# A change to a kernel

A Trainium2 kernel in Tile. Each change is traced through the code before it is run; then its result is given, and at the end why.

## The inputs

From the reference program:

~~~python
D_MODEL = 1024
BATCH = 1
SEQ = 256
DEPTH = 4
N_MIXERS = 3
N_MEM = 256
GRID_W = 64
HEAD_DIM = 64
ROPE_THETA = 10000.0
LN_EPS = 1e-5
RMS_EPS = 1e-6
MASK_VALUE = -1e30
FNET_GROUPS = 4
GQA_Q_HEADS = D_MODEL // HEAD_DIM
GQA_KV_HEADS = GQA_Q_HEADS // 4
Q_BLOCK = 128
DIL_PAIRS = ((128, 1), (512, 4), (2048, 16))
DIL_GROUPS = len(DIL_PAIRS)
DIL_HEADS = D_MODEL // HEAD_DIM
DIL_WIDTH = DIL_GROUPS * DIL_HEADS * HEAD_DIM
MEM_HEADS = 4
MEM_WIDTH = MEM_HEADS * HEAD_DIM
BRANCH_WIDTH = D_MODEL
INNER = BRANCH_WIDTH + MEM_WIDTH
TAIL = INNER + MEM_WIDTH
COLS_A = TAIL
COLS_B = GQA_Q_HEADS * HEAD_DIM + 2 * GQA_KV_HEADS * HEAD_DIM + TAIL
COLS_C = 3 * DIL_WIDTH + TAIL
N_LAYERS_A = (DEPTH + 2) // 3
N_LAYERS_B = (DEPTH + 1) // 3
N_LAYERS_C = DEPTH // 3
DEEPNORM_ALPHA = (2.0 * DEPTH) ** 0.25
DEEPNORM_BETA = (8.0 * DEPTH) ** -0.25
DEPTH_2 = 2
CHUNK = 128
D_MIX = D_MODEL
GMLP_HEADS = 4
GMLP_HEAD_DIM = 64
GMLP_W = GMLP_HEADS * GMLP_HEAD_DIM
SSD_HEADS = 6
def setup_inputs(seed=0):
    out = dict(first_inputs(seed))
    for name, value in second_inputs(seed + 1).items():
        if name != "x":
            out[name + "_2"] = value
    return out
def setup_inputs(seed=0):
    import zlib
    import numpy as np
    out = dict(_drawn_inputs(seed))
    spreads = {}
    factors = {'mem': 2.999,
     'w_mem_kv': 2.778,
     'q_norm_g': 8.0,
     'k_norm_g': 8.0,
     'gmlp_v_norm_g_2': 21.351,
     'gmlp_b_s_2': 8.0,
     'ssd_conv_b_2': 2.865,
     'ssd_norm_g_2': 4.023,
     'mla_q_norm_g_2': 8.0,
     'mla_kv_norm_g_2': 8.0,
     'final_norm_g_2': 22.465,
     'norm_mlp_g_2': 2.864}
    for name, (base, spread) in spreads.items():
        noise = np.random.default_rng([zlib.crc32(name.encode()), seed]).standard_normal(out[name].shape)
        drawn = base * np.exp(spread * noise) if base else spread * noise
        out[name] = __import__('jax').numpy.asarray(drawn.astype(out[name].dtype))
    for name, factor in factors.items():
        out[name] = (out[name] * factor).astype(out[name].dtype)
    return out
~~~

## The kernel

This version passes the check below. Parts that the changes do not touch are left out, as marked.

~~~python
import math
from contextlib import ExitStack
import concourse.bass as bass
import concourse.tile as tile
from concourse import mybir
from concourse.masks import make_identity
from concourse._compat import with_exitstack
F32 = mybir.dt.float32
F32R = mybir.dt.float32r
BF16 = mybir.dt.bfloat16
AF = mybir.ActivationFunctionType
ALU = mybir.AluOpType
AX = mybir.AxisListType
PSUM = bass.MemoryType.PSUM
P = 128
T = 256
D = 1024
PC = 1024
DEPTH = 4
ALPHA = (2.0 * DEPTH) ** 0.25
LN_EPS = 1e-5
RMS_EPS = 1e-6
GELU_C = 0.044715
GELU_S = math.sqrt(2.0 / math.pi)
# ... lines 25 to 36 left out
        for key, n in LAYER2:
# ... lines 38 to 46 left out
ORDER = ((0, 1, 2, 3, 8, 9, 4, 5, 6, 7), (0, 1, 2, 3, 8, 9, 4, 5, 6, 7), (8, 9, 0, 1, 2, 3, 4, 5, 6, 7))
END_ORDER = ((4, 0, 8), (3, 2, 6), (4, 4, 4), (3, 2, 6), (3, 4, 4), (3, 4, 4))
P_ORDER = (0, 1, 5, 6, 7, 2, 3, 4)
WIDTH = dict(memT=1024, wmem=1024, dftc=516, dftt=768, a=1024, b=1024, c=1024, o=1024, cq=844, ckv=1024,
             qb=576, kvb=768, xs=768, bc=1024, uv=1024, z=768, ws=512, p=1024, m1=1024, m2=1024)
def width(key):
    return WIDTH[key] if key in WIDTH else WIDTH[key[:-1]]
def used(key):
    return 512 if key.startswith("dftt") else width(key)
@with_exitstack
def kernel_body(ctx: ExitStack, tc: tile.TileContext, x_in, wall, vec, tabs, small, out, dbg=None):
    nc = tc.nc
    V, A, G, PE = nc.vector, nc.scalar, nc.gpsimd, nc.tensor
    pool = lambda name, bufs, **kw: ctx.enter_context(tc.tile_pool(name=name, bufs=bufs, **kw))
    cst = pool("cst", 1)
    scratch = pool("dram", 1, space=bass.MemoryType.DRAM).tile([T, D], F32, name="scratch")
    wp = pool("wp", 1)
    ab = pool("ab", 1)
    psum = pool("psum", 1, space=PSUM)
    def acc(shape):
        return psum.tile(shape, F32, tag="acc", name="acc", bufs=3)
    def scp(shape):
        return psum.tile(shape, F32, tag="sc", name="sc", bufs=2)
    def tpp(shape):
        return psum.tile(shape, F32, tag="tp", name="tp", bufs=2)
    def pvp(shape):
        return psum.tile(shape, F32, tag="pv", name="pv", bufs=1)
    def st(n, dt=F32):
        return ab.tile([P, n], dt, tag=f"st{n}", name=f"st{n}", bufs=8)
    def pt(shape, dt=F32):
        return ab.tile(shape, dt, tag="P", name="pt", bufs=4)
    def dump(name, ap, idx=None):
        if dbg is not None and name in dbg:
            d = dbg[name] if idx is None else dbg[name][idx]
            nc.sync.dma_start(d, ap)
# ... lines 82 to 85 left out
    NRAW, NW, AHEAD, HOLD = 4, 12, 2, 2
    def load_raw(n):
        key, _ = order[n]
        w = used(key)
        t = wp.tile([P, PC], F32, tag="raw", name="raw", bufs=NRAW)
        ins = nc.sync.dma_start(t[:, :w], wall[n][:, :w]).ins
        if key.startswith("ws"):
            G.affine_select(
                out=t[:, :w].rearrange("p (h t) -> p h t", h=4), in_=t[:, :w].rearrange("p (h t) -> p h t", h=4),
                pattern=[[0, 4], [1, P]], compare_op=ALU.is_ge, fill=0.0, base=0, channel_multiplier=-1)
        raws[n] = t
        return ins
    class Halves:
        def __init__(self, tiles, cut):
            self.tiles, self.cut = tiles, cut
        def __getitem__(self, at):
            p, c = at
            i = c.start // self.cut
            return self.tiles[i][p, c.start - i * self.cut:c.stop - i * self.cut]
    splits, late = [], dict(after=None, skip=0, n=0)
    def tail_of_chain():
        late["skip"] -= 1
        if late["skip"] < 0 and late["n"] > 0:
            late["n"] -= 1
            return tc.issue_after(late["after"])
        return ExitStack()
    def split_w(n):
        key, _ = order[n]
# ... lines 114 to 116 left out
        for c in (slice(0, cut), slice(cut, w)):
            k = c.stop - c.start
            h = wp.tile([P, PC // 2], F32R, tag="wh", name="wh", bufs=NW)
            l = wp.tile([P, PC // 2], F32R, tag="wl", name="wl", bufs=NW)
# ... lines 121 to 124 left out
            if len(splits) > HOLD:
                for i, before in zip((ih, il), splits[-1 - HOLD]):
                    tc.add_manual_dep(i, before.name, mybir.DependencyInfo(
# ... lines 128 to 132 left out
    def behind():
        return tc.issue_after(urgent[0]) if urgent[0] is not None else ExitStack()
    def W(key, i, ahead=AHEAD):
        n = where[(key, i)]
        while state["split"] <= min(n + ahead, len(order) - 1):
            while state["raw"] <= min(state["split"] + 1, len(order) - 1):
                load_raw(state["raw"])
                state["raw"] += 1
            split_w(state["split"])
            state["split"] += 1
        return wts[n]
    def split(h, l, src, scale=None, eng=None):
        if scale is None:
            A.copy(out=h, in_=src)
            return (eng or V).tensor_tensor(out=l, in0=src, in1=h.bitcast(F32), op=ALU.subtract).ins
        else:
            A.activation(out=h, in_=src, func=AF.Copy, scale=scale)
            return (eng or V).scalar_tensor_tensor(
                out=l, in0=src, scalar=scale, in1=h.bitcast(F32), op0=ALU.mult, op1=ALU.subtract).ins
    def pool_sub(out, a, b):
        G.tensor_tensor(out=out, in0=a, in1=b, op=ALU.subtract)
    def pool_add(out, a, b):
        G.tensor_tensor(out=out, in0=a, in1=b, op=ALU.add)
    done = [None]
    class Group:
        def __init__(self, out, n, bank=None):
            self.out, self.bank = out, bank if bank is not None else {}
            self.bank["n"] = self.bank.get("n", 0) + 3 * n
        def add(self, a, b):
            (ah, al), (bh, bl) = a, b
            bk = self.bank
            for s, m in ((ah, bh), (ah, bl), (al, bh)):
                i = bk["i"] = bk.get("i", 0) + 1
                done[0] = PE.matmul(out=self.out, lhsT=s, rhs=m, start=(i == 1), stop=(i == bk["n"]), skip_group_check=True).ins
    sc_read = []
    def add_pairs(pairs):
        last, before = None, sc_read[-2:]
        for ga, a0, b0, gb_, a1, b1 in pairs:
            for n in range(3):
                for gr, (ah, al), (bh, bl) in ((gb_, a1, b1), (ga, a0, b0)):
                    s, m = ((ah, bh), (ah, bl), (al, bh))[n]
                    bk = gr.bank
                    i = bk["i"] = bk.get("i", 0) + 1
                    with (tc.high_priority() if True else ExitStack()):
                        with (tc.issue_after(last) if last is not None else ExitStack()):
                            last = PE.matmul(out=gr.out, lhsT=s, rhs=m, start=(i == 1), stop=(i == bk["n"]), skip_group_check=True).ins
                    for r in before:
                        tc.add_manual_dep(last, r.name, mybir.DependencyInfo(
                            mybir.DependencyClass.Sync, mybir.DependencyReason.DATA))
                    before = []
    def hl(pair, f):
        return f(pair[0]), f(pair[1])
    END = object()
    def run(steps):
        while True:
            try:
                next(steps)
            except StopIteration as e:
                return e.value
    def weave(fill, pairs, per, depth):
        pairs, live, more = list(pairs), [], True
        while more or pairs or live:
            for _ in range(per):
                more = more and next(fill, END) is not END
            live = [g for g in live if next(g, END) is not END]
            if pairs and len(live) < depth and pairs[0][0]():
                g = pairs.pop(0)[1]()
                next(g)
                live.append(g)
    ident = cst.tile([P, P], F32, name="ident")
    make_identity(nc, ident)
    mhalf = cst.tile([P, 12], F32, name="mhalf")
    G.memset(mhalf, -0.5)
    x = cst.tile([P, 2, D], F32, name="x")
    xTh = cst.tile([P, 8, T], F32R, name="xTh")
    xTl = cst.tile([P, 8, T], F32R, name="xTl")
    for n in range(4):
        load_raw(n)
    nc.sync.dma_start(x[:, 0, :], x_in[0:P, :])
    with tc.issue_after(load_raw(4)):
        nc.sync.dma_start(x[:, 1, :], x_in[P:2 * P, :])
    state["raw"] = 5
    def bcast(dst, off, n):
        nc.sync.dma_start(dst, vec[off:off + n].partition_broadcast(P))
    normed = [None]
    def rsqrt(src, n, mul, eps, res=None):
        o = res if res is not None else st(n)
        v = st(n)
        G.tensor_scalar(out=v, in0=src, scalar1=mul, scalar2=eps, op0=ALU.mult, op1=ALU.add)
        G.tensor_tensor(out=o, in0=v, in1=mhalf[:, 0:n], op=ALU.pow)
        return o
    def transpose_x(hf, blk, src, order_):
        tp = scp([P, 4, P])
        for j in range(4):
            PE.transpose(tp[:, j, :], src[:, j * P:(j + 1) * P], ident)
        k = slice(4 * blk, 4 * blk + 4)
        if order_ == "seq":
            for j in range(4):
                f = lambda t: t[:, 4 * blk + j, hf * P:(hf + 1) * P].rearrange("p (a b c) -> p a b c", a=8, b=4, c=4)
                r = split(f(xTh), f(xTl), tp[:, j, :].rearrange("p (c b a) -> p a b c", a=8, b=4, c=4))
        else:
            c = slice(hf, T, 2) if order_ == "class" else slice(hf * P, (hf + 1) * P)
            r = split(xTh[:, k, c], xTl[:, k, c], tp)
        sc_read.append(r)
    def mm_out(dst, key, ys, npieces, by_class=False, ready=lambda i: True, n_end=0):
        gr, last = {}, npieces - 4
        keep, skip, n_late = END_ORDER[n_end]
        for hf in range(2):
            for blk in range(2):
                gr[hf, blk] = Group((tpp if hf + blk == 2 else acc)([P, 512]), npieces)
        def go(i, hf, blks=(0, 1)):
            w = W(key, i, AHEAD if i < last else 0)
            for blk in blks:
                gr[hf, blk].add(hl(ys(i), lambda t: t[:, hf::2] if by_class else t[:, hf * P:(hf + 1) * P]),
                                hl(w, lambda t: t[:, blk * 512:(blk + 1) * 512]))
        for i in range(last):
            while not ready(i):
                yield
            go(i, 0)
            go(i, 1)
            yield
        while not all(ready(i) for i in range(last, npieces)):
            yield
        for hf in range(2):
            for blk in range(2):
                for i in range(last, npieces):
                    with (tc.issue_after(first) if hf and i >= npieces - keep else ExitStack()):
                        go(i, hf, (blk,))
                mid = done[0]
                with behind():
                    dst(hf, blk, gr[hf, blk].out)
            if hf == 0:
                first = mid
                urgent[0] = normed[0]
                W(key, npieces - 1)
            else:
                late.update(after=normed[0], skip=skip, n=n_late)
            yield
        urgent[0] = None
    ssx = {}
    def square(hf, b):
        if b == 0:
            ssx[hf] = st(2)
        j = pt([P, 512])
        A.activation(out=j, in_=x[:, hf, b * 512:(b + 1) * 512], func=AF.Square, scale=1.0 / 32,
                     accum_out=ssx[hf][:, b:b + 1])
    def rms_x(hf):
        v, r = st(1), st(1)
        G.tensor_scalar(out=v, in0=ssx[hf][:, 0:1], scalar1=ssx[hf][:, 1:2], scalar2=RMS_EPS, op0=ALU.add, op1=ALU.add)
        G.tensor_tensor(out=r, in0=v, in1=mhalf[:, 0:1], op=ALU.pow)
        return r
    def norm_x(hf, g):
        r = rms_x(hf)
        for b in range(2):
            c = slice(b * 512, (b + 1) * 512)
            t = pt([P, 512])
            normed[0] = V.scalar_tensor_tensor(out=t, in0=x[:, hf, c], scalar=r, in1=g[:, c], op0=ALU.mult, op1=ALU.mult).ins
            transpose_x(hf, b, t, None)
    def load_gn(off):
        t = ab.tile([P, D], F32, tag="gn", name="gn", bufs=1)
        bcast(t, off, D)
        return t
    gn = [None]
    zero = cst.tile([P, 512], BF16, name="zero")
    G.memset(zero, 0.0)
    def keep_warm(n):
        t = scp([P, 512])
        for i in range(n):
            PE.matmul(out=t, lhsT=zero[:, 0:P], rhs=zero, start=(i == 0), stop=(i == n - 1))
    p1 = ExitStack()
    pool1 = p1.enter_context(tc.tile_pool(name="p1", bufs=1))
    def ph(shape, dt=F32R):
        return pool1.tile(shape, dt, tag="ph", name="ph", bufs=20)
    sg = pool1.tile([P, 10, T], F32, name="sg")
    mkT = [pool1.tile([P, 2, T], F32R, name=f"mkT{i}") for i in range(2)]
    mv = [pool1.tile([P, 2, T], F32R, name=f"mv{i}") for i in range(2)]
    rtab = pool1.tile([P, 2, 4, 64], F32, name="rtab")
    mask = pool1.tile([P, 2, 512], BF16, name="mask")
    def load_gb(i):
        ts = [ph([P, 512], F32) for _ in range(4)]
        for n, t in enumerate(ts):
            bcast(t, 2048 * i + 512 * n, 512)
        return ts
    bn = {}
    def stats(hf, b):
        if b == 0:
            bn[hf] = ab.tile([P, 2, 6], F32, tag="bn", name="bn", bufs=2)
        V.bn_stats(out=bn[hf][:, b, :], in_=x[:, hf, b * 512:(b + 1) * 512])
    def layer_norm(hf, gb, order_=None):
        s6 = bn[hf]
        ms = st(2)
# ... lines 324 to 358 left out
    for hf in range(2):
# ... lines 360 to 362 left out
    dump("h0", x)
    def proj_N(key, blk, hf_major=False, rows_=None):
        ps = [acc([P, 512]) for _ in range(2)]
        gr = [Group(ps[hf], 8) for hf in range(2)]
        rows_ = rows_ or (lambda t, k, hf: t[:, k, hf * P:(hf + 1) * P])
        def go(i, hf):
            w = W(key, 4 * blk + i)
            for kk in range(2):
                k = 2 * i + kk
                gr[hf].add((rows_(xTh, k, hf), rows_(xTl, k, hf)), hl(w, lambda t: t[:, kk * 512:(kk + 1) * 512]))
        for n, (i, hf) in enumerate([(i, hf) for hf in range(2) for i in range(4)] if hf_major else
                                    [(i, hf) for i in range(4) for hf in range(2)]):
            go(i, hf)
            if n % 2:
                yield
        return ps
    def proj_T(key, blk, alloc=None):
        ps = [(alloc or acc)([P, 2, T]) for _ in range(2)]
# ... lines 381 to 392 left out
    def gate(ps, c0):
        th = ab.tile([P, 2, T], F32, tag="th", name="th", bufs=2)
# ... lines 395 to 409 left out
    def pt_tiles():
        return (ab.tile([P, 512], F32R, tag="PTh", name="PTh", bufs=3),
                ab.tile([P, 512], F32R, tag="PTl", name="PTl", bufs=3))
    def transpose_bank(srcs):
        tp = tpp([P, 512])
        n = 0
        for off, s in srcs:
            PE.transpose(tp[:, off:off + P], s, ident)
            n = max(n, off + P)
        h, l = pt_tiles()
        split(h[:, :n], l[:, :n], tp[:, :n])
        return h, l
    ys = {}
    def finish_y(c):
        t = ph([P, 2, T])
        A.copy(out=t[:, 0, :], in_=sg[:, c, :])
        pool_sub(t[:, 1, :], sg[:, c, :], t[:, 0, :].bitcast(F32))
        ys[c] = t
    def finish(pv, c):
        for e in range(2):
            r = slice(64 * e, 64 * e + 64)
            if c in has_gate:
                V.scalar_tensor_tensor(out=sg[r, c, :], in0=pv[r, e, :], scalar=0.5, in1=sg[r, c, :],
                                       op0=ALU.mult, op1=ALU.mult)
            else:
                A.copy(out=sg[r, c, :], in_=pv[r, e, :])
        (has_y if c in has_gate else has_branch).add(c)
    def pair_dense(q, k, v, bias_scale, c):
# ... lines 438 to 465 left out
        finish(pv, c)
    def memory_pair(qm, i):
        rows = lambda e: slice(64 * e, 64 * e + 64)
        return pair_dense(lambda e, hf: hl(qm, lambda t: t[rows(e), i, hf * P:(hf + 1) * P]),
                          lambda e: hl(mkT, lambda t: t[rows(e), i, :]),
                          lambda kc: hl(mv, lambda t: t[:, kc, i * P:(i + 1) * P]), None, 8 + i)
    def tail(key, blk0, by_class=False):
        half = lambda hf: slice(hf, T, 2) if by_class else slice(hf * P, (hf + 1) * P)
        ps = yield from proj_N(key, blk0, True, lambda t, k, hf: t[:, k, half(hf)])
        qm = (ph([P, 2, T]), ph([P, 2, T]))
        for hf in range(2):
            t = pool1.tile([P, 512], F32, tag="tq", name="tq", bufs=2)
            th = pool1.tile([P, 256], F32, tag="tqh", name="tqh", bufs=2)
            with tc.high_priority():
                A.activation(out=t[:, 0:256], in_=ps[hf][:, 0:256], func=AF.Copy, scale=0.125)
                A.activation(out=th, in_=ps[hf][:, 256:512], func=AF.Tanh, scale=0.5)
                V.scalar_tensor_tensor(out=t[:, 256:512], in0=th, scalar=1.0, in1=ps[hf][:, 256:512], op0=ALU.add, op1=ALU.mult)
            tp = tpp([P, 4, P])
            for j in range(4):
                PE.transpose(tp[:, j, :], t[:, j * P:(j + 1) * P], ident)
            split(qm[0][:, :, half(hf)], qm[1][:, :, half(hf)], tp[:, 0:2, :])
            A.copy(out=sg[:, 8:10, half(hf)], in_=tp[:, 2:4, :])
        has_gate.update((8, 9))
        return qm
    def gates(key, blk):
        for b in range(2):
            ps = yield from proj_T(key, blk + b)
            for j in range(2):
                gate(ps[j], 4 * b + 2 * j)
    def out_and_norm(i, order_, next_order=None):
        gb = []
        def add(hf, blk, ps):
            c = slice(blk * 512, (blk + 1) * 512)
            with tc.high_priority():
                V.scalar_tensor_tensor(out=x[:, hf, c], in0=x[:, hf, c], scalar=ALPHA, in1=ps, op0=ALU.mult, op1=ALU.add)
                stats(hf, blk)
                if blk == 1:
                    layer_norm(hf, gb, next_order)
        def ready(n):
            if order_[n] not in has_y:
                return False
            if n == 5 and not gb:
                gb.extend(load_gb(i + 1))
                if next_order == "rms":
                    gn[0] = load_gn(10496)
            for c in order_[n:n + 3]:
                if c in has_y and c not in ys:
                    finish_y(c)
            return True
        ys.clear()
        yield from mm_out(add, f"o{i}", lambda n: (ys[order_[n]][:, 0, :], ys[order_[n]][:, 1, :]), 10, i == 2, ready, i)
        for t in (has_gate, has_branch, has_y):
            t.clear()
        dump(f"h{i + 1}", x)
    def layer_fourier(i):
        j = i // 3
        key = f"a{j}"
        dc = W(f"dftc{j}", 0)
        dt_ = [W(f"dftt{j}", n) for n in range(2)]
        uv = []
        mid = ph([P, 2, 2, P])
        G.memset(mid.bitcast(F32), 0.0)
        for g in range(4):
            uh, ul = ph([P, 2, 258]), ph([P, 2, 258])
            for hf in range(2):
                tp = tpp([P, 258])
                gr = Group(tp, 2)
                for kc in range(2):
                    k = 2 * g + kc
                    gr.add((xTh[:, k, hf * P:(hf + 1) * P], xTl[:, k, hf * P:(hf + 1) * P]),
                           hl(dc, lambda t: t[:, kc * 258:(kc + 1) * 258]))
                split(uh[:, hf, :], ul[:, hf, :], tp)
            for n, t in enumerate((uh, ul)):
                G.tensor_copy(out=mid[:, n, :, 32 * g:32 * g + 1], in_=t[:, :, 128:129])
            uv.append((uh, ul))
        qm = run(tail(key, 0))
        odd = [pool1.tile([P, 2, T], F32, tag="odd", name="odd", bufs=2) for _ in range(2)]
        def positions(g):
            sp = scp([P, 2, T])
            bk = {}
            for part in range(2):
# ... lines 547 to 553 left out
            o = odd[g // 2][:, g % 2, :]
            sc_read.append(V.tensor_tensor(out=o, in0=sp[:, 0, :], in1=r, op=ALU.subtract).ins)
            G.dma_start(sg[0:127, 2 * g + 1, :], o[1:128])
        def middle():
            sp = scp([P, T])
            gr = Group(sp, 2)
            for kc in range(2):
                gr.add(hl((mid[:, 0], mid[:, 1]), lambda t: t[:, kc, :]), hl(dt_[kc], lambda t: t[:, 0:T]))
            r = pt([P, T])
            sc_read.append(A.copy(out=r, in_=sp).ins)
            G.dma_start(sg[127:128, 1:8:2, :], r[0:128:32, :])
            has_branch.update(range(8))
        def fill():
            for g in range(4):
                positions(g)
                yield
            middle()
            yield from gates(key, 1)
            yield from out_and_norm(i, ORDER[0], "rms" if i == DEPTH - 1 else None)
        weave(fill(), [(lambda: True, lambda m=m: memory_pair(qm, m)) for m in range(2)], 2, 2)
    def rope(ps, n, cos, sin, w, eng=None):
        t1 = ab.tile([P, 512], F32, tag="t1", name="t1", bufs=2)
        t2 = ab.tile([P, 512], F32, tag="t2", name="t2", bufs=2)
        v = lambda t: t[:, :n * 64].rearrange("p (n d) -> p n d", d=64)
        b = lambda t: t.unsqueeze(1).to_broadcast([P, n, 64])
        src = ps.rearrange("p (n d) -> p n d", d=64)
        with tc.high_priority():
            V.tensor_tensor(out=v(t1), in0=src, in1=b(cos), op=ALU.mult)
            V.tensor_tensor(out=v(t2), in0=src, in1=b(sin), op=ALU.mult)
        four = lambda t: t[:, :n * 64].rearrange("p (n t w) -> p n t w", t=2, w=w)
        for s in range(2):
            pool_add(four(t1)[:, :, s, :], four(t1)[:, :, s, :], four(t2)[:, :, 1 - s, :])
        return t1
    def sum_squares(ps, n, dst):
        sq = pt([P, n, 64])
        with tc.high_priority():
            A.activation(out=sq, in_=ps.rearrange("p (n d) -> p n d", d=64), func=AF.Square)
        V.tensor_reduce(out=dst, in_=sq, axis=AX.X, op=ALU.add)
    def layer_gqa(i):
        key = "b"
        tab, gqk = ph([P, 2, 4, 64], F32), ph([P, 4, 64], F32)
        bcast(gqk.rearrange("p a d -> p (a d)"), 10240, 256)
        for hf in range(2):
            for s in range(2):
                V.tensor_tensor(out=tab[:, hf, 2 * s, :], in0=rtab[:, hf, 0, :], in1=gqk[:, s, :], op=ALU.mult)
                V.tensor_tensor(out=tab[:, hf, 2 * s + 1, :], in0=rtab[:, hf, 1, :], in1=gqk[:, s, :], op=ALU.mult)
        ps = run(proj_N(key, 0, True))
        kT = [[ph([P, 2, T]) for _ in range(2)] for _ in range(2)]
        vd = [[ph([P, 4, 2, 64]) for _ in range(2)] for _ in range(2)]
        for hf in range(2):
            ss = st(4)
# ... lines 605 to 615 left out
            for n in range(4):
                PE.transpose(tp[:, n, :], kd[:, n].rearrange("p e d -> p (e d)"), ident)
            for n in range(2):
                c = slice(hf * P, (hf + 1) * P)
                split(kT[n][0][:, :, c], kT[n][1][:, :, c], tp[:, 2 * n:2 * n + 2, :])
        qT = {}
        qs = pool1.tile([P, 16, 2], F32, name="qs")
        rows = lambda e: slice(64 * e, 64 * e + 64)
        def queries(b):
            ps = yield from proj_N(key, 1 + b)
            for n in range(2):
                qT[2 * b + n] = (ph([P, 2, T]), ph([P, 2, T]))
            for hf in range(2):
                ss = st(8)
# ... lines 630 to 634 left out
                for n in range(4):
                    PE.transpose(tp[:, n, :], rq[:, n * P:(n + 1) * P], ident)
                c = slice(hf * P, (hf + 1) * P)
                for n in range(2):
                    t = qT[2 * b + n]
                    split(t[0][:, :, c], t[1][:, :, c], tp[:, 2 * n:2 * n + 2, :])
        def pair(c):
            kv = c // 2
            return pair_dense(
                lambda e, hf: hl(qT[c // 2], lambda t: t[rows(e), c % 2, hf * P:(hf + 1) * P]),
                lambda e: hl(kT[kv // 2], lambda t: t[rows(e), kv % 2, :]),
                lambda kc: hl(vd[kc], lambda t: t[:, kv].rearrange("p e d -> p (e d)")),
                lambda e: qs[:, 2 * c + e, :], c)
        ready = set()
        def fill():
            for b in range(2):
                yield from queries(b)
            ready.update(range(8))
            qm.append((yield from tail(key, 3)))
            ready.update((8, 9))
            yield from gates(key, 4)
            yield from out_and_norm(i, ORDER[1], "class")
        qm = []
        weave(fill(), [(lambda c=c: c in ready, lambda c=c: pair(c) if c < 8 else memory_pair(qm[0], c - 8))
                       for c in ORDER[1]], 1, 3)
    def pair_dilated(qk, v, c):
        rows = lambda e: slice(64 * e, 64 * e + 64)
        pr = {}
        for hf in range(2):
            hc = slice(hf * P, (hf + 1) * P)
            sc, bk = [scp([P, 512]) for _ in range(2)], [{}, {}]
            gs = [[Group(sc[e][:, 0:T] if g == 0 else sc[e][:, P + g * P:2 * P + g * P], 1, bk[e]) for g in range(3)]
                  for e in range(2)]
            todo = []
            for g in (2, 1, 0):
                kc = slice(0, T) if g == 0 else hc
                a, b = [(hl(qk[g], lambda t: t[rows(e), 0, hc]), hl(qk[g], lambda t: t[rows(e), 1, kc])) for e in range(2)]
                todo.append((gs[0][g], *a, gs[1][g], *b))
            add_pairs(todo)
            for e in range(2):
                p = pt([P, 512])
                nm, sm, r = st(1), st(1), st(1)
                sc_read.append(V.tensor_tensor_reduce(out=p, in0=sc[e], in1=mask[:, hf, :], scale=-0.125, scalar=3.0e38,
                                                      op0=ALU.add, op1=ALU.min, accum_out=nm).ins)
                A.activation(out=p, in_=p, func=AF.Exp, bias=nm, scale=-1.0, accum_out=sm)
# ... lines 680 to 689 left out
        for kc in range(2):
            for s, m in ((0, 0), (0, 1), (1, 0)):
                PE.matmul(out=pv, lhsT=v[0][:, s, kc, :], rhs=pts[kc][m], start=(n == 0), stop=False,
                          skip_group_check=True)
                n += 1
        for g in (1, 2):
            for hf in range(2):
                for s, m in ((0, 0), (0, 1), (1, 0)):
                    n += 1
                    PE.matmul(out=pv[:, :, hf * P:(hf + 1) * P], lhsT=v[g][:, s, hf, :],
                              rhs=pts[1 + g][m][:, hf * T:(hf + 1) * T], start=False, stop=(n == tot),
                              skip_group_check=True)
        finish(pv, c)
    def layer_dilated(i):
        key = "c"
        kinds = []
        for p in range(8):
            kinds += [(p, "q", 0), (p, "k", 0), (p, "q", 1), (p, "k", 1), (p, "q", 2), (p, "k", 2)]
            kinds += [(p, "v", 0), (p, "v", 1), (p, "v", 2)]
        roped, vt, qm = {}, {}, []
        def projections(b):
            ps = yield from proj_N(key, 1 + b)
            cur = kinds[4 * b:4 * b + 4]
            s = 0
            while s < 4:
                e = s
                while e < 4 and (cur[e][1] == "v") == (cur[s][1] == "v") and cur[e][0] == cur[s][0]:
                    e += 1
                for hf in range(2):
                    src = ps[hf][:, s * P:e * P]
                    if cur[s][1] != "v":
                        r = rope(src, 2 * (e - s), rtab[:, hf, 2, :], rtab[:, hf, 3, :], 32)
                        for n in range(s, e):
                            roped[cur[n], hf] = r[:, (n - s) * P:(n - s + 1) * P]
                    else:
                        for n in range(s, e):
                            if cur[n] not in vt:
                                vt[cur[n]] = ph([P, 2, 2, P])
                            t = vt[cur[n]]
                            with tc.high_priority():
                                split(t[:, 0, hf, :], t[:, 1, hf, :], ps[hf][:, n * P:(n + 1) * P])
                s = e
            for p in range(8):
                for g in range(3):
                    kk = [(p, "q", g), (p, "k", g)]
                    if all((a, 0) in roped for a in kk):
                        tp = scp([P, 2, T])
                        for s, a in enumerate(kk):
                            for hf in range(2):
                                PE.transpose(tp[:, s, hf * P:(hf + 1) * P], roped.pop((a, hf)), ident)
                        t = (ph([P, 2, T]), ph([P, 2, T]))
                        sc_read.append(split(t[0], t[1], tp))
                        vt[p, "qk", g] = t
        def fill():
            qm.append((yield from tail(key, 0, True)))
            for b in range(18):
                yield from projections(b)
            yield from gates(key, 19)
            yield from out_and_norm(i, ORDER[2], "seq")
        def ready(c):
            return bool(qm) if c >= 8 else (c, "v", 2) in vt
        def pair(c):
            if c >= 8:
                return memory_pair(qm[0], c - 8)
            return pair_dilated([vt.pop((c, "qk", g)) for g in range(3)], [vt.pop((c, "v", g)) for g in range(3)], c)
        weave(fill(), [(lambda c=c: ready(c), lambda c=c: pair(c)) for c in ORDER[2]], 2, 3)
        for hf in range(2):
            for c in range(4):
                nc.gpsimd.dma_start(
                    scratch[hf * P:(hf + 1) * P, :].rearrange("(a b c) d -> c b a d", a=8, b=4, c=4)[c],
                    x[32 * c:32 * c + 32, hf, :])
        for hf in range(2):
            nc.gpsimd.dma_start(x[:, hf, :], scratch[hf * P:(hf + 1) * P, :])
    layer_fourier(0)
    nc.scalar.dma_start(rtab, tabs[:, 0:512].rearrange("p (h k d) -> p h k d", h=2, k=4))
    for hf in range(2):
# ... lines 766 to 771 left out
    p1.close()
    sc_read.clear()
    p2 = ctx.enter_context(tc.tile_pool(name="p2", bufs=1))
    def ph2(shape, dt=F32R):
        return p2.tile(shape, dt, tag="ph2", name="ph2", bufs=12)
    r2 = p2.tile([P, 2, 2, 32], F32, name="r2")
    nc.scalar.dma_start(r2, tabs[:, 1536:1664].rearrange("p (h k d) -> p h k d", h=2, k=2))
    cmask = p2.tile([P, T], F32, name="cmask")
    nc.scalar.dma_start(cmask, tabs[:, 1664:1920])
    tri = p2.tile([P, P], F32, name="tri")
# ... lines 782 to 784 left out
    identb = p2.tile([P, P], BF16, name="identb")
    smaskb = p2.tile([P, P], BF16, name="smaskb")
    A.copy(out=identb, in_=ident)
    A.copy(out=smaskb, in_=smask)
    def load_g(off, n, tag, bufs=1):
        t = p2.tile([P, n], F32, tag=tag, name=tag, bufs=bufs)
        bcast(t, off, n)
        return t
    def proj2_N(key, n, kper, hf_major=False):
        ps = [acc([P, n]) for _ in range(2)]
        gr = [Group(ps[hf], 8) for hf in range(2)]
        m = 8 // kper
        for i, hf in [(i, hf) for hf in range(2) for i in range(m)] if hf_major else [(i, hf) for i in range(m) for hf in range(2)]:
            w = W(key, i)
            for kk in range(kper):
                k = kper * i + kk
                gr[hf].add((xTh[:, k, hf * P:(hf + 1) * P], xTl[:, k, hf * P:(hf + 1) * P]),
                           hl(w, lambda t: t[:, kk * n:(kk + 1) * n]))
            if hf:
                yield
        return ps
    def proj2_T(key, n, kper):
        nch = n // P
        banks = [acc([P, 2, T]) for _ in range((nch + 1) // 2)]
        ps = [banks[c // 2][:, c % 2, :] for c in range(nch)]
        bk = [{} for _ in banks]
        gr = [Group(ps[c], 8, bk[c // 2]) for c in range(nch)]
        for i in range(8 // kper):
            w = W(key, i)
            for c in range(nch):
                for kk in range(kper):
                    gr[c].add(hl(w, lambda t: t[:, kk * n + c * P:kk * n + (c + 1) * P]),
                              (xTh[:, kper * i + kk, :], xTl[:, kper * i + kk, :]))
            yield
        return ps
    def rms_rows(src, n, mul, eps):
        j, ss = pt([P, n]), st(1)
        A.activation(out=j, in_=src, func=AF.Square, accum_out=ss)
        return rsqrt(ss, 1, mul, eps)
    def rope32(dst, src, n, hf, r=None):
        t1 = ab.tile([P, n, 2, 16], F32, tag="t1", name="t1", bufs=2)
        t2 = ab.tile([P, n, 2, 16], F32, tag="t2", name="t2", bufs=2)
        f = lambda t: t.rearrange("p n t w -> p n (t w)")
        b = lambda k: r2[:, hf, k, :].unsqueeze(1).to_broadcast([P, n, 32])
        for k, t in enumerate((t1, t2)):
            if r is None:
                V.tensor_tensor(out=f(t), in0=src, in1=b(k), op=ALU.mult)
            else:
                V.scalar_tensor_tensor(out=f(t), in0=src, scalar=r, in1=b(k), op0=ALU.mult, op1=ALU.mult)
        for s in range(2):
            pool_add(dst[:, :, 16 * s:16 * s + 16], t1[:, :, s, :], t2[:, :, 1 - s, :])
    def layer2(l):
        VO = 10496 + l * 3712
# ... lines 838 to 842 left out
        gn[0] = load_gn(VO + 2688)
        cw = p2.tile([P, 29], F32, tag="cw", name="cw", bufs=2)
# ... lines 845 to 849 left out
        rn = p2.tile([P, 2, 2], F32, tag="rn", name="rn")
        kr = p2.tile([P, 2, 1, 32], F32, tag="kr", name="kr")
        dtr = p2.tile([P, 2, 6], F32, tag="dtr", name="dtr")
        cqT = [ph2([P, 2, T]) for _ in range(3)]
        ckvT = [ph2([P, 2, T]) for _ in range(2)]
        def low_rank(ps, n, g, dst, k):
            for hf in range(2):
                j, ss, t = pt([P, 128 * n]), st(1), pt([P, 128 * n])
                A.activation(out=j, in_=ps[hf][:, 0:128 * n], func=AF.Square, accum_out=ss)
                V.tensor_tensor(out=t, in0=ps[hf][:, 0:128 * n], in1=g, op=ALU.mult)
                tp = tpp([P, n, P])
                for c in range(n):
                    PE.transpose(tp[:, c, :], t[:, c * P:(c + 1) * P], ident)
                for c in range(n):
                    split(dst[c][:, 0, halves[hf]], dst[c][:, 1, halves[hf]], tp[:, c, :])
                rsqrt(ss, 1, 1.0 / (128 * n), RMS_EPS, rn[:, k, hf:hf + 1])
        ps = run(proj2_N(f"cq{l}", 422, 2, True))
        for hf in range(2):
# ... lines 868 to 870 left out
        ps = run(proj2_N(f"ckv{l}", 256, 4))
        low_rank(ps, 2, gckv, ckvT, 1)
        d12 = dtr.rearrange("p c h -> p (c h)")
        dt12 = p2.tile([P, 12], F32, tag="dt12", name="dt12")
        dta = p2.tile([P, 12], F32, tag="dta", name="dta")
        nacol = p2.tile([P, 12], F32, tag="nacol", name="nacol")
# ... lines 877 to 884 left out
        for kk in range(8, 0, -1):
# ... lines 886 to 895 left out
        PE.matmul(out=pcol, lhsT=tri, rhs=dta, start=True, stop=True)
        eacol = p2.tile([P, 6], F32, tag="eacol", name="eacol")
        V.tensor_scalar(out=nacol, in0=pcol, scalar1=-1.0, scalar2=None, op0=ALU.mult)
        A.activation(out=eacol, in_=pcol[:, 6:12], func=AF.Exp)
        dec = [p2.tile([P, 6, P], F32, tag="dec", name="dec", bufs=2) for _ in range(2)]
# ... lines 901 to 913 left out
        xb = p2.tile([P, 5, T], F32, tag="xb", name="xb")
        BC = [ph2([P, 2, T]) for _ in range(2)]
        def conv(pss, c0):
            for c, src in enumerate(pss, c0):
                A.activation(out=xb[:, c, :], in_=src, func=AF.Identity, scale=cw[:, 4 * c + 3:4 * c + 4],
                             bias=cw[:, 20 + c:21 + c])
                for s in range(1, 4):
                    V.scalar_tensor_tensor(out=xb[:, c, s:], in0=src[:, :T - s], scalar=cw[:, 4 * c + 3 - s:4 * c + 4 - s],
                                           in1=xb[:, c, s:], op0=ALU.mult, op1=ALU.add)
                th = ab.tile([P, T], F32, tag="th", name="th", bufs=2)
                A.activation(out=th, in_=xb[:, c, :], func=AF.Tanh, scale=0.5)
                V.scalar_tensor_tensor(out=xb[:, c, :], in0=th, scalar=1.0, in1=xb[:, c, :], op0=ALU.add, op1=ALU.mult)
                if c >= 3:
                    split(BC[c - 3][:, 0, :], BC[c - 3][:, 1, :], xb[:, c, :], 0.5)
        q32, k32 = {}, {}
        vT = [p2.tile([P, 2, 384], F32R, tag=f"vT{s}", name="vT") for s in range(2)]
        def heads():
            wq = [W(f"qb{l}", n) for n in range(3)]
            wk = [W(f"kvb{l}", n) for n in range(2)]
            for hf in range(2):
                hc = halves[hf]
                q32[hf] = p2.tile([P, 6, 96], F32, tag="q32", name="q32", bufs=2)
                k32[hf] = p2.tile([P, 6, 96], F32, tag="k32", name="k32", bufs=2)
# ... lines 937 to 1001 left out
        zs = p2.tile([P, 2, 384], F32, tag="zs", name="zs")
        y1 = [p2.tile([P, 384], F32, tag="y1", name="y1", bufs=2) for _ in range(2)]
# ... lines 1004 to 1019 left out
        def weights(c, pcb):
            for g in range(2):
                w = dec[c][:, 3 * g:3 * g + 3, :]
                V.tensor_tensor(out=w, in0=w, in1=pcb[g][:, c, :].unsqueeze(1).to_broadcast([P, 3, P]), op=ALU.mult)
            wT[c] = (p2.tile([P, 6, P], F32R, tag="wTh", name="wTh"), p2.tile([P, 6, P], F32R, tag="wTl", name="wTl"))
            split(wT[c][0], wT[c][1], dec[c])
# ... lines 1026 to 1050 left out
        def ssd():
# ... lines 1052 to 1060 left out
            Bk = [p2.tile([P, P], F32R, tag=f"Bk{s}", name=f"Bk{s}") for s in range(2)]
# ... lines 1062 to 1089 left out
            wT[1] = (p2.tile([P, 6, P], F32R, tag="wTh", name="wTh"), p2.tile([P, 6, P], F32R, tag="wTl", name="wTl"))
# ... lines 1091 to 1095 left out
        def add(hf, blk, ps):
            c = slice(blk * 512, (blk + 1) * 512)
            with tc.high_priority():
                V.tensor_tensor(out=x[:, hf, c], in0=x[:, hf, c], in1=ps, op=ALU.add)
                square(hf, blk)
                if blk == 1:
                    norm_x(hf, gn[0])
# ... lines 1103 to 1105 left out
        def spatial():
            ps = yield from proj2_N(f"uv{l}", 512, 2)
            for hf in range(2):
                a, th = pt([P, 512]), ab.tile([P, 512], F32, tag="th", name="th", bufs=2)
# ... lines 1110 to 1120 left out
        def state_inputs():
            pbc = yield from proj2_T(f"bc{l}", 256, 4)
            pxs = yield from proj2_T(f"xs{l}", 384, 2)
            decay()
            conv(pbc, 3)
            conv(pxs, 0)
            convolved.append(True)
        def state_gate():
            ps = yield from proj2_N(f"z{l}", 384, 2)
            for hf in range(2):
                th = ab.tile([P, 384], F32, tag="th", name="th", bufs=2)
                A.activation(out=th, in_=ps[hf], func=AF.Tanh, scale=0.5)
                V.scalar_tensor_tensor(out=zs[:, hf, :], in0=th, scalar=1.0, in1=ps[hf], op0=ALU.add, op1=ALU.mult)
            gated_z.append(True)
# ... lines 1135 to 1151 left out
        def rest():
            yield from mm_out(add, f"p{l}", lambda n: (ycat[P_ORDER[n]][:, 0, :], ycat[P_ORDER[n]][:, 1, :]), 8,
                              ready=lambda n: P_ORDER[n] in ycat, n_end=4 + l)
        def fill():
            yield from state_inputs()
            yield from state_gate()
            yield from spatial_out()
            yield from rest()
# ... lines 1160 to 1180 left out
        def up(b):
            ps = run(proj_T(f"m1{l}", b, alloc=tpp))
            for j in range(2):
                s = pt([P, 2, T])
                A.activation(out=s, in_=ps[j], func=AF.Relu)
                V.tensor_tensor(out=s, in0=s, in1=ps[j], op=ALU.mult)
                h_, l_ = ph2([P, 2, T]), ph2([P, 2, T])
                split(h_, l_, s)
                for k in range(2):
                    hid[4 * b + 2 * j + k] = (h_[:, k, :], l_[:, k, :])
        gr = {}
        for hf in range(2):
            for blk in range(2):
                gr[hf, blk] = Group((acc if hf == 0 else scp)([P, 512]), 32)
        def down(n, hf, blks=(0, 1)):
            w = W(f"m2{l}", n)
            for blk in blks:
                gr[hf, blk].add(hl(hid[n], lambda t: t[:, hf * P:(hf + 1) * P]),
                                hl(w, lambda t: t[:, blk * 512:(blk + 1) * 512]))
        up0()
        gn[0] = load_gn(10496 + (l + 1) * 3712)
# ... lines 1202 to 1222 left out
    for hf in range(2):
# ... lines 1224 to 1235 left out
def _tables():
# ... lines 1237 to 1250 left out
    def cs(pos, dim):
        f = (10000.0 ** (-(np.arange(0, dim, 2, dtype=np.float32) / np.float32(dim)))).astype(np.float32)
        a = (pos.astype(np.float32)[:, None] * f[None, :]).astype(np.float32).astype(np.float64)
        return np.cos(a), np.sin(a)
    def tabs(c, s):
        return np.concatenate([c, c], 1), np.concatenate([s, -s], 1)
# ... lines 1257 to 1261 left out
    NEG = -1e30
    mask = np.full((2, 128, 512), NEG)
    p = np.arange(256)
    for hf in range(2):
# ... lines 1266 to 1280 left out
def _layout(inp):
    import numpy as np
    I = {k: np.asarray(v) for k, v in inp.items()}
# ... lines 1284 to 1287 left out
    def put(key, i, a):
        a = a.reshape(128, -1)
        assert a.shape[1] == width(key), (key, a.shape)
        wall[pos[(key, i)], :, :a.shape[1]] = a
    def cols(key, w, idx, ncol, kper):
        K = w.shape[0] // 128
        n = 0
        for b in range(0, len(idx), ncol):
            blk = w[:, idx[b:b + ncol]].reshape(K // kper, kper, 128, -1).transpose(0, 2, 1, 3)
            for piece in blk:
                put(key, n, piece)
                n += 1
    def rows(key, w, idx):
        w = w[idx].reshape(-1, 128, w.shape[1])
        for n, piece in enumerate(w):
            put(key, n, piece)
# ... lines 1304 to 1357 left out
def build(shapes, dbg_names=()):
    import concourse.bacc as _bacc
    import concourse.tile as _tile
    nc = _bacc.Bacc("TRN2", target_bir_lowering=False, num_devices=1)
    ap = {k: nc.dram_tensor(f"in_{k}_dram", s, F32, kind="ExternalInput").ap() for k, s in shapes.items()}
    out = nc.dram_tensor("out_0_dram", (256, 1024), F32, kind="ExternalOutput").ap()
    dbg = {n: nc.dram_tensor(f"dbg_{n}", (128, 2, 1024), F32, kind="ExternalOutput").ap() for n in dbg_names}
    with _tile.TileContext(nc, schedule_with_timeline_sim=True) as tc:
        kernel_body(tc, ap["x_in"], ap["wall"], ap["vec"], ap["tabs"], ap["small"], out, dbg=dbg or None)
    return nc
def kernel(**inputs):
    from concourse.bass_utils import run_bass_kernel_spmd as _run
    a = _layout(inputs)
    nc = build({k: v.shape for k, v in a.items()})
    r = _run(nc, [{f"in_{k}_dram": v for k, v in a.items()}], core_ids=[0])
    return r.results[0]["out_0_dram"].reshape(1, 256, 1024)
~~~

## The check

Each version is built for the chip and then run in the instruction-level simulator with its race detector on. The run must end, and the outputs must be finite and agree with the reference within bounds. A version can fail by a data race, a semaphore race, a deadlock, NaN or inf, wrong values, a read of memory that it has not written, or a refusal by the build. The simulator fills memory that was never written with NaN and refuses most reads of bytes that still belong to an earlier tile. Tile gives a tile its slot at its first write; tiles of one tag take their slots in the order in which the code first writes them, while other ready work may be reordered; a deadlock over slots is found when the kernel is built. The race detector takes semaphore waits and drains, with what follows from them, as order. Queue order serves between TensorE's matmuls and transposes, except in the row-tile case below; on another engine it does not order a compute instruction's write after an earlier compute instruction's read, whatever the distance. It also counts as data races, when nothing orders them, two engines on one PSUM bank and 32-partition quadrant, reads included; two matmuls from different row tiles of one tiling mode into one bank and quadrant; and two Pool instructions in which different Q7 cores both read or both write the same 16 partitions, the cores being counted from each operand's start partition. A wait on an engine's compute instruction covers its earlier compute instructions. Most reads of SBUF or PSUM bytes last written under another tensor's name are refused, padding included.

## Change 1, to the kernel above

~~~diff
--- before.py
+++ after.py
@@ -224,15 +224,11 @@
     def transpose_x(hf, blk, src, order_):
         tp = scp([P, 4, P])
         for j in range(4):
-            PE.transpose(tp[:, j, :], src[:, j * P:(j + 1) * P], ident)
+            to = tp[:, j, :].rearrange("p (a b c) -> p c b a", a=8, b=4, c=4) if order_ == "seq" else tp[:, j, :]
+            PE.transpose(to, src[:, j * P:(j + 1) * P], ident)
         k = slice(4 * blk, 4 * blk + 4)
-        if order_ == "seq":
-            for j in range(4):
-                f = lambda t: t[:, 4 * blk + j, hf * P:(hf + 1) * P].rearrange("p (a b c) -> p a b c", a=8, b=4, c=4)
-                r = split(f(xTh), f(xTl), tp[:, j, :].rearrange("p (c b a) -> p a b c", a=8, b=4, c=4))
-        else:
-            c = slice(hf, T, 2) if order_ == "class" else slice(hf * P, (hf + 1) * P)
-            r = split(xTh[:, k, c], xTl[:, k, c], tp)
+        c = slice(hf, T, 2) if order_ == "class" else slice(hf * P, (hf + 1) * P)
+        r = split(xTh[:, k, c], xTl[:, k, c], tp)
         sc_read.append(r)
     def mm_out(dst, key, ys, npieces, by_class=False, ready=lambda i: True, n_end=0):
         gr, last = {}, npieces - 4
@@ -572,7 +568,7 @@
             yield from out_and_norm(i, ORDER[0], "rms" if i == DEPTH - 1 else None)
         weave(fill(), [(lambda: True, lambda m=m: memory_pair(qm, m)) for m in range(2)], 2, 2)
     def rope(ps, n, cos, sin, w, eng=None):
-        t1 = ab.tile([P, 512], F32, tag="t1", name="t1", bufs=2)
+        t1 = pool1.tile([P, 512], F32, tag="rot", name="rot", bufs=5)
         t2 = ab.tile([P, 512], F32, tag="t2", name="t2", bufs=2)
         v = lambda t: t[:, :n * 64].rearrange("p (n d) -> p n d", d=64)
         b = lambda t: t.unsqueeze(1).to_broadcast([P, n, 64])
@@ -707,8 +703,30 @@
             kinds += [(p, "q", 0), (p, "k", 0), (p, "q", 1), (p, "k", 1), (p, "q", 2), (p, "k", 2)]
             kinds += [(p, "v", 0), (p, "v", 1), (p, "v", 2)]
         roped, vt, qm = {}, {}, []
+        waiting = []
+        def flush():
+            with tc.issue_after(done[0]):
+                for p, g, rs in waiting:
+                    tp = scp([P, 2, T])
+                    for n, r in enumerate(rs):
+                        PE.transpose(tp[:, n // 2, (n % 2) * P:(n % 2 + 1) * P], r, ident)
+                    t = (ph([P, 2, T]), ph([P, 2, T]))
+                    sc_read.append(split(t[0], t[1], tp))
+                    vt[p, "qk", g] = t
+            waiting.clear()
+        def behind_half(steps):
+            n = 0
+            while True:
+                try:
+                    next(steps)
+                except StopIteration as e:
+                    return e.value
+                n += 1
+                if n == 2:
+                    flush()
+                yield
         def projections(b):
-            ps = yield from proj_N(key, 1 + b)
+            ps = yield from behind_half(proj_N(key, 1 + b))
             cur = kinds[4 * b:4 * b + 4]
             s = 0
             while s < 4:
@@ -733,21 +751,16 @@
                 for g in range(3):
                     kk = [(p, "q", g), (p, "k", g)]
                     if all((a, 0) in roped for a in kk):
-                        tp = scp([P, 2, T])
-                        for s, a in enumerate(kk):
-                            for hf in range(2):
-                                PE.transpose(tp[:, s, hf * P:(hf + 1) * P], roped.pop((a, hf)), ident)
-                        t = (ph([P, 2, T]), ph([P, 2, T]))
-                        sc_read.append(split(t[0], t[1], tp))
-                        vt[p, "qk", g] = t
+                        waiting.append((p, g, [roped.pop((a, hf)) for a in kk for hf in range(2)]))
         def fill():
             qm.append((yield from tail(key, 0, True)))
             for b in range(18):
                 yield from projections(b)
+            flush()
             yield from gates(key, 19)
             yield from out_and_norm(i, ORDER[2], "seq")
         def ready(c):
-            return bool(qm) if c >= 8 else (c, "v", 2) in vt
+            return bool(qm) if c >= 8 else all((c, *k) in vt for k in (("qk", 0), ("qk", 1), ("qk", 2), ("v", 2)))
         def pair(c):
             if c >= 8:
                 return memory_pair(qm[0], c - 8)
~~~

### Trace

1. The hunks in diff order.
 - `transpose_x`: for "seq" each PE transpose writes its PSUM slice through a permuted view. One `split` over `[P,4,P]` then serves every order. Tag "sc", xTh and xTl.
 - `rope`: t1 moves from `ab` tag "t1" (2 bufs) to `pool1` tag "rot" (5 bufs, 2048 B each).
 - `layer_dilated`: new `waiting`, `flush`, `behind_half`; `proj_N` is wrapped.
 - `projections`: q/k transposes become an append to `waiting`.
 - `fill`: a `flush()` after block 17. `ready` asks for all three "qk" keys and ("v",2).

2. Does the permuted output put token n where the old read did? Old: column n = c*32+b*8+a of `tp` went to position a*16+b*4+c of xTh. New: `"p (a b c) -> p c b a"` walks c (step 1, count 4), b (step 4, count 4), a (step 16, count 8). The n-th output therefore lands at a*16+b*4+c. For n=0 that is 0; for n=1 (a=1) it is 16; for n=127 (c=3, b=3, a=7) it is 112+12+3 = 127. `split` then copies straight into columns hf*128 to hf*128+127. The mapping is identical.

3. Is that output legal? It is fp32 in PSUM, 128 columns inside one 2 KiB bank, with the partition dim still dim 0. The Trainium skill's PSUM page warns that a transpose of 1- or 2-byte elements writes in pairs and misplaces a stepped output; src here is a slice of `x`, F32, so that warning does not bite. The non-contiguous PSUM pattern costs time only. Shape: the kernel already gives a matmul a three-dimensional output, `pv[:, :, hf * P:(hf + 1) * P]`, for a two-dimensional operand of 256 columns; the element count here is 128 = 4*4*8. The four j slices are disjoint and cover all 512 columns before the split reads them. Clearing of written bits by each transpose loses nothing, since nothing accumulates in this tile.

4. `sc_read` formerly kept the last of four "seq" splits; now it keeps the only one. Its V subtraction reads the whole bank, so the dependency covers all of it.

5. Is five slots of "rot" enough, now that reads are deferred? Kinds run nine per p, four per block. Blocks: b0 = q0k0q1k1; b1 = q2k2v0v1; b2 = v2,q0k0q1; b3 = k1q2k2v0; b4 = v1v2q0k0. Three v kinds separate one p's last k from the next p's first q, so a block has at most one rope group: two tiles, one per hf. At the ropes of b3, b2's two tiles are alive because q1 awaits k1; with b3's two that makes four. b3 appends (1,1) and (1,2), and block 4's `if n == 2: flush()` reads them before block 4's ropes. A leftover q never waits beyond the next block, because its k is the very next kind. The peak is four of five.

6. Could the slots form a cycle with acc? Tile 2m+1 needs tile 2m-4, from two groups back, whose transposes are traced no later than the half of the present block. Those stand behind the first-half matmuls of that block through `tc.issue_after(done[0])`. Those matmuls need acc slots, freed by the previous block's ropes, which needed only the flush at the previous block's half. Each edge points to earlier traced work, so no cycle forms here.

7. Does `issue_after` replace a needed wait? It adds order on PE only. The transpose's wait on Pool's `pool_add`, and the split's on PE, come from tile accesses. `done[0]` is set by this block's first-half `Group.add` at the latest, so it is not None. At b0 `waiting` is empty and nothing is emitted.

8. Contents: `rs` is [q hf0, q hf1, k hf0, k hf1]; n//2 gives q or k and n%2 the hf column block, as the old loops did. `roped.pop` runs after both hf were stored. Each entry keeps its slice of the rot tile, still the latest writer of those bytes until the transpose reads it.

9. Does `ready` start a pair too early or never? For p=0 the (0,2) entry is flushed at half of b2 and v2 is written at b2's end. For p=3, k2 (kind 32) and v2 (kind 35) share b8; qk2 arrives at half of b9, and `ready` holds the pair until then. For p=7, kinds 68 and 71 share b17; the `flush()` after the loop supplies it within the same `next(fill)`. No `vt.pop` misses its key.

10. "ph" has 20 slots: 2 for qm and 9 per pair. Pairs 0 and 1 fill 20 by b4's end. (2,0) formerly took slots at b4's end; now at b5's half, one weave trip later, while pair 0 starts at b2's end as before. For p=3 the start moves by one trip, but (4,0) and (4,1) move from b9's end to b10's half, so that gap is unchanged. b10's v0 and v1 do not move, but then only pair 3's 9 and six of pair 4's are needed besides any remnant of pair 2, which began at b6's end. Pressure on qk slots is not increased. Lines 680 to 689, which hold part of the pair's steps, are left out.

11. "sc": `add_pairs` waits on `sc_read[-2:]`, always earlier traced reads; flush appends its splits in trace order. PSUM remains 3+2+2+1 = 8 banks.

12. Space in phase 1, bytes per partition.
 - cst: 512+48+3*8192+1024 = 26160.
 - wp: 16384+24576+24576 = 65536.
 - ab: P 8192, gn 4096, PTh and PTl 12288, th 4096, t2 4096, t1 now 2*384 = 768 (from `rope32` with n=3), bn 96, st 1056: 34688.
 - pool1: ph 20*2064 = 41280, sg 10240, mkT and mv 8192, rtab 2048, mask 2048, tq 4096, tqh 2048, odd 4096, qs 128, rot 10240: 84416.
 
 The sum is 210800 against about 208 KiB (224 KiB less 16 KiB). Rounding each slot up to 32 B adds about 1,100, giving 211904; it still fits, with about 1 KiB left. Rounding to 128 B would exceed the limit, and a hidden 2 KiB tile would too. `kd` and similar come from left-out lines, so the total cannot be closed fully. The printed tiles fit.

13. Phase 2: `ab` "t1" is written first by `rope32` there, under its own name; `p1.close()` comes after all rot readers.

14. Weighing: the riskiest new access is the deferred read of rot tiles, closed by `if n == 2: flush()` ahead of the next ropes and by bufs=5. The permuted PSUM write is closed by fp32 and the index arithmetic. The one open doubt is SBUF space, about 1 KiB by the printed tiles. The forecast is that the version passes; a build refusal for space is the likeliest alternative.

Verdict before the run: it passes the check (chance of passing: 77 in 100).

### Result

The version passed the check.

## Why change 1 passed

A near version deadlocked:

~~~text
DeadlockException: Deadlock detected!
Tile gn_8402 (needed by I-8403, InstDMACopy from kernel.py::216) is waiting for a slot of tag 'gn' (without tag= or offset=, a tile's tag is its name) of pool 'ab' (bufs=1); all of that tag's slots are held by gn_8171.
Tile t1_3985 (needed by I-3987, InstTensorTensor from kernel.py::577) is waiting for a slot of tag 't1' (without tag= or offset=, a tile's tag is its name) of pool 'ab' (bufs=2); all of that tag's slots are held by t1_3802, t1_3808.
[cut]
~~~

From that version to this one:

~~~diff
--- before.py
+++ after.py
@@ -569,5 +569,5 @@
         weave(fill(), [(lambda: True, lambda m=m: memory_pair(qm, m)) for m in range(2)], 2, 2)
     def rope(ps, n, cos, sin, w, eng=None):
-        t1 = ab.tile([P, 512], F32, tag="t1", name="t1", bufs=2)
+        t1 = pool1.tile([P, 512], F32, tag="rot", name="rot", bufs=5)
         t2 = ab.tile([P, 512], F32, tag="t2", name="t2", bufs=2)
         v = lambda t: t[:, :n * 64].rearrange("p (n d) -> p n d", d=64)
~~~

The change could most easily have broken on the rotated tiles, now read later. Block 2 ends with q1 of pair 1; its k1 is in block 3. So `waiting.append` holds q1 until the flush at block 4's half, and `tc.issue_after(done[0])` puts its transposes behind block 4's first matmuls. Those write both `acc` tiles; with `bufs=3`, the second needs a bank that block 3's ropes must first read. Block 3's ropes need two tiles while block 2's two are held. Four are therefore live, and `tag="rot", name="rot", bufs=5` covers them.

The near version kept two "t1" slots. Its message has `t1_3985` waiting while `t1_3802` and `t1_3808` hold both. These are likely block 3's first rope tile and block 2's two; the message names no block. The rope waits for a slot, the slot for the q1 transposes, those for block 4's matmuls, and those for the rope. The `gn` line is likely a consequence; the rest is cut.

The starting kernel also had two slots. There, q1's transposes read only q1 and `ident`, with no edge to later matmuls, so they could run before block 3's ropes. The rule, from the message and code: a slot is freed only after its tile's last access, here its last reader.

On a chip. No chip run of this version is shown, and a pass in the simulator leaves that open.

The trace in hindsight. The forecast was right. Steps 5 and 6 decided it: four live tiles against five slots, and the chain from rope to flush to matmul to `acc`. One detail of step 10 is false: the tail and every block yield four times and `weave` takes two steps of `fill` per trip, so a block's end and the next block's half fall in the same trip. (2,0) therefore moves by one step of `fill`, not by a trip, and the start of p=3 does not move by a trip; the verdict did not rest on this. Recounted: block 2 holds v2, q0, k0, q1 and block 3 holds k1, q2, k2, v0; blocks 6 to 8 also peak at four. The SBUF tiles of phase 1 sum to 210800 bytes. Step 6 did not say that two slots would close the cycle. Step 12 could not count `kd`, and step 10 left part of the pair's steps unseen; the pass settles both doubts for the build and simulator.

To carry over. When a change delays the reads of a pooled tile behind later matmuls, count the tiles live until those reads, and follow whether those matmuls need a PSUM slot that only the next writers of the same tag release.
